# One modulated block: mLSTM and HGRN mixers, then a gated feed-forward

A Trainium2 kernel in Tile, and a series of changes to it. Each change is traced through the code, then its result is given.

The kernel first builds a modulation vector: each `mod(j)` loads a `wmod` tile into the two-slot `mr` pool and reduces it against `cb`, the Silu of `c` on every partition. `make_u` scales the transposed input by that modulation and splits it into high and low float32r parts; the input projection, in the order of `STAGES`, multiplies them by weight tiles split the same way in `wr`, `wh` and `wl`, three matmuls per product, into eight PSUM banks. The mLSTM and HGRN generators run between weight tiles, and the output projection, the normalisations and the gated feed-forward follow. Dependency tracking on tiles orders the engines, slots are shared by tag, and manual edges through `table` keep each Silu, Sigmoid, Exp or Ln behind the load of its activation table. Constants and the modulation results stay in `cst`, which has one slot per tag.

## The inputs

The reference program's inputs, by name, type and shape:

~~~text
x: float32 [1, 256, 2048]
c: float32 [1, 2048]
w_mod: float32 [1, 2048, 12288]
b_mod: float32 [1, 12288]
w_in: float32 [1, 2048, 7176]
conv_w: float32 [1, 4, 1024]
conv_b: float32 [1, 1024]
b_igate: float32 [1, 4]
b_fgate: float32 [1, 4]
mlstm_norm_w: float32 [1, 1024]
hgrn_norm_w: float32 [1, 1024]
lb_logits: float32 [1, 1024]
w_out: float32 [1, 2048, 2048]
ln1_g: float32 [1, 2048]
ln1_b: float32 [1, 2048]
w_gate: float32 [1, 2048, 5632]
w_up: float32 [1, 2048, 5632]
w_down: float32 [1, 5632, 2048]
ln2_g: float32 [1, 2048]
ln2_b: float32 [1, 2048]
~~~

## The kernel

This version passes the check below.

~~~python
import concourse.bass as bass
from concourse import mybir
F32 = mybir.dt.float32
F32R = mybir.dt.float32r
U8 = mybir.dt.uint8
AF = mybir.ActivationFunctionType
ALU = mybir.AluOpType
P = 128
T = 256
D = 2048
KT = D // P
DFF = 5632
FB = DFF // P
ALPHA = 2.0 ** 0.25
EPS = 1e-5
TINY = 2.0**-63
LOGMAX = 43.5
LEVELS = (2, 4, 8, 16, 32)
SECT = {"fq": 3080, "qk": 0, "i": 5128, "g": 6152, "v": 1024, "o": 2048}
ORDER = ("qk", "g", "i", "v")
def stages(*ends):
    out, done = [], {}
    for names, end in ends:
        for n in names.split():
            for i in range(1 if n == "fq" else 2):
                out.append((n, i, done.get((n, i), 0), end))
                done[n, i] = end
    return out
STAGES = stages(("fq qk g i v", 4), ("qk g i v", 8), ("fq qk g i v", 16), ("o", 16))
LAG = 0
FIRST = 34
MIX = (("qk g i", "first"), ("v", "second"), ("o", "p last n"))
NATIVE = ((), ())
PRI = dict(w=400, e=0, m=-200)
PK = {}
_at = 0
for _n, _w in (("bmod", 96), ("cw", 32), ("cb", 8), ("mn", 8), ("hn", 8), ("lb", 8), ("l1g", 16), ("l1b", 16), ("l2g", 16), ("l2b", 16), ("big", 1), ("bfg", 1), ("c", 16)):
    PK[_n] = (_at, _at + _w)
    _at += _w
NPK = _at
NCST = 320
NMK = 384
PE_SECT = ()
DVE_SECT = ()
RATE = (0.45, 0.4, 0.5)
CFG = dict(big=10, med=10, wr=4, mr=2, wh=5, wl=5, s5=4, t=3, cm=2)
def win_plan():
    plan = []
    def cols(s, i, k0, n):
        c0 = SECT[s] + 512 * i
        for k in range(k0, k0 + n, 4):
            if s in "iv":
                plan.extend([(k, 2, c0, 512), (k + 2, 2, c0, 512)])
            else:
                plan.extend([(k, 4, c0, 256), (k, 4, c0 + 256, 256)])
    for s, i, k0, k1 in STAGES:
        if s == "fq":
            for k in range(k0, k1):
                for c in range(2):
                    plan.append((k, 1, SECT["fq"] + 1024 * c, 1024))
        else:
            cols(s, i, k0, k1 - k0)
    return plan
def build(nc, tc, d):
    from contextlib import ExitStack
    with ExitStack() as ctx:
        cst = ctx.enter_context(tc.tile_pool(name="cst", bufs=1))
        wr = ctx.enter_context(tc.tile_pool(name="wr", bufs=CFG["wr"]))
        wh = ctx.enter_context(tc.tile_pool(name="wh", bufs=CFG["wh"]))
        wl = ctx.enter_context(tc.tile_pool(name="wl", bufs=CFG["wl"]))
        mr = ctx.enter_context(tc.tile_pool(name="mr", bufs=CFG["mr"]))
        big = ctx.enter_context(tc.tile_pool(name="big", bufs=CFG["big"]))
        med = ctx.enter_context(tc.tile_pool(name="med", bufs=CFG["med"]))
        sm = ctx.enter_context(tc.tile_pool(name="sm", bufs=2))
        psp = ctx.enter_context(tc.tile_pool(name="psp", bufs=8, space=bass.MemoryType.PSUM))
        cnt = [0]
        def A(dt=F32, n=2048, name="a"):
            cnt[0] += 1
            return big.tile([P, n], dt, tag="a", name=f"{name}{cnt[0]}")
        def M(n=1024, name="m", dt=F32):
            cnt[0] += 1
            return med.tile([P, n], dt, tag="m", name=f"{name}{cnt[0]}")
        def ps():
            cnt[0] += 1
            return psp.tile([P, 512], F32, tag="ps", name=f"ps{cnt[0]}")
        def S(n, tag, p=P, bufs=None, dt=F32):
            cnt[0] += 1
            kw = {} if bufs is None else {"bufs": bufs}
            return sm.tile([p, n], dt, tag=tag, name=f"{tag}{cnt[0]}", **kw)
        sets = {AF.Exp: "natural_log_exp_and_others", AF.Ln: "natural_log_exp_and_others", AF.Silu: "silu_and_others", AF.Sigmoid: "sigmoid_and_others"}
        table = {"set": None, "load": None, "used": []}
        order = mybir.DependencyInfo(mybir.DependencyClass.NoSync, mybir.DependencyReason.DATA)
        def use_set(f):
            if table["set"] == sets[f]:
                return
            load = nc.scalar.preload_act_table_set(sets[f]).ins
            for i in table["used"]:
                tc.add_manual_dep(load, i.name, order, reason="table")
            table.update(set=sets[f], load=load, used=[])
        def act(out, in_, f, **kw):
            if f in sets:
                use_set(f)
            i = nc.scalar.activation(out, in_, f, **kw).ins
            if f in sets:
                tc.add_manual_dep(i, table["load"].name, order, reason="table")
                table["used"].append(i)
            return i
        tt = nc.vector.tensor_tensor
        ts = nc.vector.tensor_scalar
        stt = nc.vector.scalar_tensor_tensor
        mm = nc.tensor.matmul
        cb = cst.tile([P, D], F32, name="cb")
        pk = cst.tile([P, NPK], F32, name="pk")
        nc.sync.dma_start(pk, d["pk"])
        kc = cst.tile([P, NCST], F32, name="kc")
        nc.sync.dma_start(kc[:, 0:128], d["kc"][:, 0:128])
        kr = cst.tile([P, 256], F32R, name="kr")
        mk = cst.tile([P, NMK], U8, name="mk")
        def pc(n, i=0, w=1):
            return pk[:, PK[n][0] + i : PK[n][0] + i + w]
        ident = kc[:, 0:128]
        eps = cst.tile([P, 1], F32, name="eps")
        nc.gpsimd.memset(eps, EPS)
        ones = {}
        for n in (128, 256):
            ones[n] = cst.tile([P, P], F32, name=f"ones{n}")
            nc.gpsimd.memset(ones[n], 1.0 / n)
        one = cst.tile([P, P], F32, name="one1")
        nc.gpsimd.memset(one, 1.0)
        ca = cst.tile([P, 16], F32, name="ca")
        act(ca, pc("c", 0, 16), AF.Silu)
        for b in range(4):
            o = ps()
            for j in range(4):
                nc.tensor.transpose(o[:, P * j : P * j + P], ca[:, 4 * b + j : 4 * b + j + 1].broadcast_to([P, P]), ident)
            if b % 2:
                nc.vector.tensor_copy(cb[:, 512 * b : 512 * b + 512], o)
            else:
                act(cb[:, 512 * b : 512 * b + 512], o, AF.Copy)
        init = cst.tile([P, 96], F32, name="init")
        nc.vector.tensor_copy(init, pc("bmod", 0, 96))
        for s in (1, 2, 4, 5):
            ts(init[:, 16 * s : 16 * s + 16], pc("bmod", 16 * s, 16), 1.0, None, ALU.add)
        modc = cst.tile([P, 96], F32, name="modc")
        def mod(j):
            t = mr.tile([P, D], F32, tag="m", name=f"m{j}")
            nc.gpsimd.dma_start(t, d["wmod"][j])
            table["mod"] = nc.vector.tensor_tensor_reduce(t, t, cb, 1.0, init[:, j : j + 1], ALU.mult, ALU.add, modc[:, j : j + 1]).ins
            yield
        def run(gen):
            for _ in gen:
                pass
        def mod_pe(i, s):
            acc = psp.tile([P, 512], F32, tag="ps", name=f"mp{s}")
            for k in range(KT):
                t = mr.tile([P, 2048], F32, tag="m", name=f"mk{s}_{k}")
                nc.sync.dma_start(t, d["wmk"][KT * i + k])
                for j in range(4):
                    mm(acc[32 * j : 32 * j + 32, :], ca[:, k : k + 1].broadcast_to([P, 32]), t[:, 512 * j : 512 * j + 512], start=k == 0, stop=k == KT - 1, tile_position=(0, 32 * j), skip_group_check=True)
                if k < KT - 1:
                    yield
            row = S(512, "s5", bufs=CFG["s5"])
            act(row, acc, AF.Copy)
            o = ps()
            for j in range(4):
                nc.tensor.transpose(o[:, P * j : P * j + P], row[:, P * j : P * j + P], ident)
            for j in range(4):
                c = slice(16 * s + j, 16 * s + 16, 4)
                tt(modc[:, c], o[:, P * j : P * j + P : 32], init[:, c], ALU.add)
            yield
        def col(s, k):
            return modc[:, 16 * s + k : 16 * s + k + 1]
        def wtile(src, n=2048, cut=1024):
            for a in range(0, n, cut):
                m = min(cut, n - a)
                cnt[0] += 1
                r = wr.tile([P, 1024], F32, tag="w", name=f"wr{cnt[0]}")
                nc.sync.dma_start(r[:, :m], src[a // cut][:, :m])
                h = wh.tile([P, 1024], F32R, tag="h", name=f"wh{cnt[0]}")
                l = wl.tile([P, 1024], F32R, tag="l", name=f"wl{cnt[0]}")
                with tc.high_priority(PRI["w"]):
                    act(h[:, :m], r[:, :m], AF.Copy)
                    tt(l[:, :m], r[:, :m], h[:, :m].bitcast(F32), ALU.subtract)
                yield h, l
        def wraw(src):
            for a in range(2):
                cnt[0] += 1
                r = wr.tile([P, 1024], F32, tag="w", name=f"wr{cnt[0]}")
                nc.sync.dma_start(r, src[a])
                yield r, None
        def gN(bank, w, nk, n, u, k0, first, last):
            for b in range(n // P):
                o = bank[:, b * T : b * T + T]
                for k in range(nk):
                    mm(o, w[:, k * n + b * P : k * n + b * P + P], kt(u, k0 + k), start=first and k == 0 and b == 0, stop=last and k == nk - 1, skip_group_check=True)
        def split(hi, lo, src):
            act(hi, src, AF.Copy)
            tt(lo, src, hi.bitcast(F32), ALU.subtract)
        def pair(n):
            return [A(F32R, name=f"{n}h{i}") for i in range(2)], [A(F32R, name=f"{n}l{i}") for i in range(2)]
        def kt(tiles, k):
            if len(tiles) > 2:
                return tiles[k]
            t = tiles[k // 8]
            return t[:, (k % 8) * T : (k % 8) * T + T]
        def gB(banks, h, l, nk, n, uh, ul, k0, first, last):
            for b in range(n // P):
                o = banks[b // 2][:, (b % 2) * T : (b % 2) * T + T]
                for k in range(nk):
                    wsl = slice(k * n + b * P, k * n + b * P + P)
                    st = first and k == 0 and b % 2 == 0
                    en = last and k == nk - 1
                    mm(o, h[:, wsl], kt(uh, k0 + k), start=st, stop=False, skip_group_check=True)
                    mm(o, h[:, wsl], kt(ul, k0 + k), start=False, stop=False, skip_group_check=True)
                    mm(o, l[:, wsl], kt(uh, k0 + k), start=False, stop=en, skip_group_check=True)
        def gA(banks, h, l, nk, n, uh, ul, k0, first, last):
            for t in range(2):
                o = banks[t][:, :n]
                for k in range(nk):
                    w = slice(k * n, k * n + n)
                    a = kt(uh, k0 + k)[:, t * P : t * P + P]
                    b = kt(ul, k0 + k)[:, t * P : t * P + P]
                    mm(o, a, h[:, w], start=first and k == 0, stop=False, skip_group_check=True)
                    mm(o, a, l[:, w], start=False, stop=False, skip_group_check=True)
                    mm(o, b, h[:, w], start=False, stop=last and k == nk - 1, skip_group_check=True)
        uh, ul = pair("u")
        xt = {}
        def make_u(k):
            u = S(T, "t", bufs=CFG["t"])
            if k % 4 == 0:
                xt["t"] = M(name="xT")
                if k:
                    nc.sync.dma_start(xt["t"], d["x"][k // 4])
            if k < 4:
                w = slice(k * T, k * T + T)
                nc.sync.dma_start(xt["t"][:, w], d["x"][0][:, w])
            act(u, xt["t"][:, (k % 4) * T : (k % 4) * T + T], AF.Identity, scale=col(1, k), bias=col(0, k))
            split(kt(uh, k), kt(ul, k), u)
        acc = {"q": A(name="q"), "f": A(name="f"), "i": A(name="i"), "g": A(name="g"), "qk": A(name="qk"), "v": A(name="v")}
        def evac(g, s, i, b):
            if s == "fq":
                o = acc["q" if i < 4 else "f"][:, (i % 4) * 512 : (i % 4) * 512 + 512]
            elif s in "iv":
                o = acc[s][:, i[1] * 1024 + i[0] * 512 : i[1] * 1024 + i[0] * 512 + 512]
            else:
                o = acc[s][:, i * 512 : i * 512 + 512]
            with tc.high_priority(PRI["e"]):
                if g == 0:
                    act(o, b, AF.Copy)
                else:
                    tt(o, b, o, ALU.add)
        wi = [0]
        def next_win():
            i = wi[0]
            wi[0] += 1
            return wtile(d["win"][i])
        lbt = S(32, "lbt", bufs=1)
        lb, oml = lbt[:, 16:24], lbt[:, 24:32]
        def lower_bound():
            e, pr = lbt[:, 0:8], lbt[:, 8:16]
            i = tt(e, pc("lb", 0, 8), pc("lb", 0, 8), ALU.subtract).ins
            tc.add_manual_dep(i, table["mod"].name, order, reason="late")
            act(e, e, AF.Exp)
            nc.vector.reciprocal(pr, e)
            tt(pr, pr, e, ALU.mult)
            tt(lb, pr, pr, ALU.subtract)
            ts(oml, lb, -1.0, 1.0, ALU.mult, ALU.add)
        todo = [k for k in range(KT) for _ in range(3)]
        def prep(n):
            while len(todo) > 3 * (KT - n):
                k = todo.pop(0)
                w = len(todo) % 3
                if w == 2:
                    run(mod(16 + k))
                elif w == 1:
                    run(mod(k))
                else:
                    make_u(k)
        def fq_part(k0, k1):
            banks = [ps() for _ in range(8)]
            for k in range(k0, k1):
                prep(k + 1)
                if k == 5:
                    nc.sync.dma_start(kc[:, 128:], d["kc"][:, 128:])
                    mf = M(NMK, name="mf")
                    nc.sync.dma_start(mf, d["mk"])
                    nc.vector.tensor_copy(mk, mf)
                    act(kr[:, 0:P], ident, AF.Copy)
                    act(kr[:, P:], kc[:, 192:320], AF.Copy)
                for c, (h, l) in enumerate(next_win()):
                    gB(banks[4 * c : 4 * c + 4], h, l, 1, 1024, uh, ul, k, k == k0, k == k1 - 1)
                    yield
            if k1 == KT:
                next(ga)
            for i in range(8):
                evac(k0, "fq", i, banks[i])
        def tile_part(s, i, k0, k1):
            banks = [ps(), ps()]
            prep(k1)
            for k in range(k0, k1, 4):
                for c, (h, l) in enumerate(next_win()):
                    if s in "iv":
                        gA(banks, h, l, 2, 512, uh, ul, k + 2 * c, k == k0 and c == 0, k == k1 - 4 and c == 1)
                    else:
                        gB(banks[c : c + 1], h, l, 4, 256, uh, ul, k, k == k0, k == k1 - 4)
                    yield
            for j in range(2):
                evac(k0, s, (i, j) if s in "iv" else 2 * i + j, banks[j])
        def part(s, i, k0, k1):
            return fq_part(k0, k1) if s == "fq" else tile_part(s, i, k0, k1)
        def work(st):
            return sum((k1 - k0) * (4 if s == "fq" else 1) for s, i, k0, k1 in st)
        gt = {}
        def gates():
            raw = M(576, name="wg")
            nc.sync.dma_start(raw, d["wg"])
            h = wh.tile([P, 1024], F32R, tag="h", name="wgh")[:, :576]
            l = wl.tile([P, 1024], F32R, tag="l", name="wgl")[:, :576]
            with tc.high_priority(PRI["w"]):
                split(h, l, raw)
            o = psp.tile([P, 512], F32, tag="ps", name="gps")
            for k in range(KT):
                w = slice(36 * k, 36 * k + 36)
                mm(o[:36, :T], h[:, w], kt(uh, k), start=k == 0, stop=False, skip_group_check=True)
                mm(o[:36, :T], h[:, w], kt(ul, k), start=False, stop=False, skip_group_check=True)
                mm(o[:36, :T], l[:, w], kt(uh, k), start=False, stop=k == KT - 1, skip_group_check=True)
            yield
            r0, r1 = M(name="grow")[:4], M(name="grow")[:4]
            row = lambda i: (r0 if i < 4 else r1)[:, (i % 4) * T : (i % 4) * T + T]
            act(row(0), o[:4, :T], AF.Identity, bias=pc("big")[:4])
            act(row(1), o[32:36, :T], AF.Identity, bias=pc("bfg")[32:36])
            act(row(2), row(1), AF.Abs)
            act(row(2), row(2), AF.Exp, scale=-1.0)
            act(row(2), row(2), AF.Ln, bias=1.0)
            stt(row(1), row(1), 0.0, row(2), ALU.min, ALU.subtract)
            nc.gpsimd.memset(row(3), 1.0)
            nc.vector.tensor_tensor_scan(row(4), row(3), row(1), 0.0, ALU.mult, ALU.add)
            tt(row(0), row(0), row(4), ALU.subtract)
            nc.vector.tensor_tensor_scan(row(5), row(3), row(0), 0.0, ALU.mult, ALU.max)
            tt(row(4), row(4), row(5), ALU.add)
            ts(row(6), row(5), -1.0, None, ALU.mult)
            ts(row(4), row(4), -LOGMAX, None, ALU.max)
            act(row(7), row(4), AF.Exp, scale=-1.0)
            yield
            o = ps()
            for t in range(2):
                nc.tensor.transpose(o[:, 4 * t : 4 * t + 4], row(0)[:, t * P : t * P + P], ident[:4, :4])
            a = S(8, "acol", bufs=1)
            act(a, o[:, :8], AF.Copy)
            gt["a"], gt["rows"] = a, r1[:, 2 * T : 4 * T]
            yield
        ga = gates()
        nf = max(n for n, st in enumerate(STAGES) if st[0] == "fq")
        head, tail = STAGES[: nf + 1], STAGES[nf + 1 :]
        start = work(head[:1])
        total = work(head) - LAG * 4
        done = 0
        for st in head:
            gen = part(*st)
            unit = work([st]) / (2 * (st[3] - st[2]) if st[0] == "fq" else (st[3] - st[2]) // 2)
            for _ in gen:
                done += unit
                if done > start:
                    prep(min(KT, head[0][3] + (KT - head[0][3]) * (done - start) / (total - start)))
            if done == start:
                lower_bound()
        def v3(t, h=8):
            return t.rearrange("p (h t) -> p h t", h=h)
        yy = {}
        def hgrn(hf):
            W = 1024
            hs = slice(hf * W, hf * W + W)
            q, f, gg, iv = acc["q"][:, hs], acc["f"][:, hs], acc["g"][:, hs], acc["i"]
            kk = M(name="kk")
            heads = [(4 * hf + h, slice(h * T, h * T + T)) for h in range(4)]
            act(q, q, AF.Silu)
            act(kk, f, AF.Sigmoid, scale=-1.0)
            for g, sl in heads:
                act(kk[:, sl], kk[:, sl], AF.Copy, scale=oml[:, g : g + 1])
            yield
            act(f, f, AF.Sigmoid)
            for g, sl in heads:
                act(f[:, sl], f[:, sl], AF.Identity, scale=oml[:, g : g + 1], bias=lb[:, g : g + 1])
            yield
            cm = S(512, "cm", bufs=CFG["cm"])
            def blocks(l, r):
                o = ps()
                for i in range(8):
                    for j in range(2):
                        c = slice(i * P + 64 * j, i * P + 64 * j + 64)
                        mm(o[64 * j : 64 * j + 64, 64 * i : 64 * i + 64], l[:, c], r[:, c], start=True, stop=True, tile_position=(0, 64 * j), skip_group_check=True)
                return o.rearrange("p (i t) -> p i t", t=64)
            def bc(ap):
                return ap.rearrange("p (o t) -> p o t", o=1).broadcast_to([P, 8, 64])
            c3 = cm.rearrange("p (i t) -> p i t", t=64)
            tt(c3, blocks(kk, q), bc(kc[:, 128:192]), ALU.mult)
            G = q
            tt(G, q, f, ALU.mult)
            AT = A4 = None
            for li, c in enumerate((1, 2, 4, 8, 16, 32, 64)):
                if c in (16, 32):
                    b3 = blocks(kk, G)
                    for a in range(0, P, 2 * c):
                        w = a % 64 + c
                        act(c3[a : a + c, :, w : w + c], b3[a : a + c, :, w : w + c], AF.Copy)
                elif c < 64:
                    nc.vector.copy_predicated(c3, bc(mk[:, 64 * li : 64 * li + 64]), blocks(kk, G))
                else:
                    o = ps()
                    for i in range(8):
                        a = i * P
                        mm(o[0:64, 64 * i : 64 * i + 64], kk[:, a : a + 64], G[:, a + 64 : a + 128], start=True, stop=True, skip_group_check=True)
                    for e in range(2):
                        act(A4[e][0:64, :, 0:3:2, 64:128], o[0:64, T * e : T * e + T].rearrange("p (h s t) -> p h s t", h=2, s=2), AF.Copy)
                n = W // (2 * c)
                d3 = f.rearrange("p (n two c) -> p n two c", two=2, c=c)[:, :, :, 0]
                k4 = kk.rearrange("p (n two c) -> p n two c", two=2, c=c)
                g4 = G.rearrange("p (n two c) -> p n two c", two=2, c=c)
                tt(k4[:, :, 0, :], k4[:, :, 0, :], d3[:, :, 1:2].broadcast_to([P, n, c]), ALU.mult)
                tt(g4[:, :, 1, :], g4[:, :, 1, :], d3[:, :, 0:1].broadcast_to([P, n, c]), ALU.mult)
                if c < 64:
                    tt(d3[:, :, 0], d3[:, :, 0], d3[:, :, 1], ALU.mult)
                yield
                if c == 32:
                    AT = [M(768, name="AT") for _ in range(2)]
                    A4 = [t.rearrange("p (h s t) -> p h s t", h=2, s=3) for t in AT]
                    c4 = cm.rearrange("p (g h s t) -> p g h s t", g=2, h=2, s=2)
                    for e in range(2):
                        nc.gpsimd.memset(AT[e], 0.0)
                        for j in range(2):
                            pr = slice(64 * j, 64 * j + 64)
                            act(A4[e][pr, :, 0:3:2, 64 * j : 64 * j + 64], c4[pr, e], AF.Copy)
            o = ps()
            for i in range(4):
                a = i * T
                mm(o[:, P * i : P * i + P], kk[:, a : a + P], G[:, a + P : a + T], start=True, stop=True, skip_group_check=True)
            for e in range(2):
                act(A4[e][:, :, 1, :], o[:, T * e : T * e + T].rearrange("p (h t) -> p h t", h=2), AF.Copy)
            yield
            for hp in range(2):
                o = ps()
                for j in range(2):
                    h = 2 * hp + j
                    vc = (4 * hf + h) * P
                    mm(o[:, j * T : j * T + T], iv[:, vc : vc + P], AT[hp][:, j * 384 : j * 384 + 256], start=j == 0, stop=False, skip_group_check=True)
                    mm(o[:, j * T + P : j * T + T], iv[:, 1024 + vc : 1024 + vc + P], AT[hp][:, j * 384 + 256 : j * 384 + 384], start=False, stop=True, skip_group_check=True)
                sq = S(512, "s5", bufs=CFG["s5"])
                act(sq, o, AF.Square)
                m = ps()
                mm(m, ones[128], sq, start=True, stop=True)
                rs = S(512, "s5", bufs=CFG["s5"])
                act(rs, m, AF.Ln, bias=eps)
                act(rs, rs, AF.Exp, scale=-0.5)
                tt(rs, o, rs, ALU.mult)
                for j in range(2):
                    h = 2 * hp + j
                    stt(q[:, h * T : h * T + T], rs[:, j * T : j * T + T], pc("hn", 4 * hf + h), gg[:, h * T : h * T + T], ALU.mult, ALU.mult)
                yield
        def conv():
            x = acc["qk"]
            for b in range(8):
                o = b * T
                y = S(T, "t", bufs=CFG["t"])
                act(y, x[:, o : o + T], AF.Identity, scale=pc("cw", 24 + b), bias=pc("cb", b))
                for j in (2, 1, 0):
                    s = 3 - j
                    stt(y[:, s:], x[:, o : o + T - s], pc("cw", 8 * j + b), y[:, s:], ALU.mult, ALU.add)
                act(x[:, o : o + T], y, AF.Silu)
                if b % 2:
                    yield
        def mlstm_p():
            qk = acc["qk"]
            gt["pr"] = [M(768, name="pr") for _ in range(2)]
            for h in range(4):
                q = qk[:, h * T : h * T + T]
                k = qk[:, 1024 + h * T : 1024 + h * T + T]
                pr = gt["pr"][h // 2][:, 384 * (h % 2) : 384 * (h % 2) + 384]
                bm = ps()
                mm(bm[:, :T], ident[:4, h : h + 1].broadcast_to([4, P]), gt["rows"][:, :T], start=True, stop=False, skip_group_check=True)
                mm(bm[:, T : T + P], ident[:4, h : h + 1].broadcast_to([4, P]), gt["rows"][:, P:T], start=False, stop=False, skip_group_check=True)
                mm(bm[:, 0:P], kr[:, 0:P], kr[:, P:], start=False, stop=False, skip_group_check=True)
                mm(bm[:, T : T + P], kr[:, 0:P], kr[:, P:], start=False, stop=True, skip_group_check=True)
                act(pr[:, 0:T], bm[:, 0:T], AF.Exp, bias=gt["a"][:, h : h + 1])
                act(pr[:, T:], bm[:, T : T + P], AF.Exp, bias=gt["a"][:, 4 + h : 5 + h])
                s = ps()
                mm(s[:, 0:T], k[:, 0:P], q, start=True, stop=True, skip_group_check=True)
                mm(s[:, T : T + P], k[:, P:T], q[:, P:T], start=True, stop=True, skip_group_check=True)
                stt(pr, s[:, :384], P ** -0.5, pr, ALU.mult, ALU.mult)
                yield
        def b2(ap):
            return ap.rearrange("p (o t) -> p o t", o=1).broadcast_to([P, 2, T])
        def d3(t):
            return t.rearrange("p (o t) -> p o t", o=2)
        def mlstm_n():
            gt["hm"] = acc["qk"]
            v8 = V.rearrange("p (n c) -> p n c", c=256)
            vs = S(8, "vs", bufs=1)
            for i in range(2):
                for n in (2 * i, 2 * i + 1, 4 + 2 * i, 5 + 2 * i):
                    act(v8[:, n], v8[:, n], AF.Copy, accum_out=vs[:, n : n + 1])
                    ts(vs[:, n : n + 1], vs[:, n : n + 1], -1.0 / 256, None, ALU.mult)
                    act(v8[:, n], v8[:, n], AF.Identity, bias=vs[:, n : n + 1])
                yield
            for h in range(4):
                pr = gt["pr"][h // 2][:, 384 * (h % 2) : 384 * (h % 2) + 384]
                hh = gt["hm"][:, 512 * h : 512 * h + 512]
                dn = ps()
                mm(dn[:, 0:T], one, pr[:, 0:T], start=True, stop=False, skip_group_check=True)
                mm(dn[:, P:T], one, pr[:, T : T + P], start=False, stop=True, skip_group_check=True)
                mm(dn[:, T:], ident[:4, h : h + 1].broadcast_to([4, P]), gt["rows"][:, T:], start=False, stop=True, skip_group_check=True)
                nm = ps()
                for j in range(2):
                    c = h * T + j * P
                    mm(nm[:, j * T : j * T + T], V[:, c : c + P], pr[:, 0:T], start=j == 0, stop=False, skip_group_check=True)
                    mm(nm[:, j * T + P : j * T + T], V[:, 1024 + c : 1024 + c + P], pr[:, T : T + P], start=False, stop=True, skip_group_check=True)
                em = S(512, "s5", bufs=CFG["s5"])
                ld, r2 = em[:, :T], em[:, T:]
                act(r2, dn[:, 0:T], AF.Abs)
                stt(r2, r2, TINY, dn[:, T:], ALU.max, ALU.max)
                act(ld, r2, AF.Ln)
                act(r2, ld, AF.Exp, scale=-2.0)
                sq = S(512, "s5", bufs=CFG["s5"])
                act(sq, nm, AF.Square)
                yield
                mm(dn[:, :T], ones[256], sq[:, :T], start=True, stop=False, skip_group_check=True)
                mm(dn[:, :T], ones[256], sq[:, T:], start=False, stop=True, skip_group_check=True)
                tt(r2, dn[:, :T], r2, ALU.mult)
                act(r2, r2, AF.Ln, bias=eps)
                stt(ld, ld, 2.0, r2, ALU.mult, ALU.add)
                act(ld, ld, AF.Exp, scale=-0.5)
                tt(d3(hh), d3(nm), b2(ld), ALU.mult)
                yield
        def hgrn_f():
            yy["h1"], yy["l1"] = A(F32R, name="yh"), A(F32R, name="yl")
            for i in range(0, 2048, 512):
                split(yy["h1"][:, i : i + 512], yy["l1"][:, i : i + 512], acc["q"][:, i : i + 512])
        def mlstm_f():
            yy["h0"], yy["l0"] = A(F32R, name="yh"), A(F32R, name="yl")
            for b in range(8):
                o = slice(b * T, b * T + T)
                stt(gt["hm"][:, o], gt["hm"][:, o], pc("mn", b), O[:, o], ALU.mult, ALU.mult)
                if b % 2:
                    o = slice(b * T - T, b * T + T)
                    split(yy["h0"][:, o], yy["l0"][:, o], gt["hm"][:, o])
        def step(gen):
            return next(gen, 0) is None
        from itertools import chain
        gt["x"] = 0
        order2 = list(range(32, 48)) + [j + k for k in range(KT) for j in (64, 48)]
        modq = (None for j in order2[:FIRST] for _ in mod(j))
        credit = [0.0]
        def mods_some(a):
            credit[0] += a
            while credit[0] >= 1:
                credit[0] -= 1
                next(modq, 0)
        def both(a, b):
            for _ in a:
                yield
                next(b, 0)
                yield
            yield from b
        ha, hb = hgrn(0), hgrn(1)
        def first():
            next(ha)
            yield
            next(ha)
            yield
            next(ga)
            yield
            next(hb)
            yield
            next(ha)
            yield
            next(hb)
            yield
            next(ga)
            yield
            for i in range(8):
                if i < 7:
                    next(ha)
                    yield
                next(hb)
                yield
        def second():
            yield from conv()
            act(acc["g"], acc["g"], AF.Silu)
            yield
        def last():
            for _ in chain(ha, hb):
                yield
        gens = {"first": (first(), 22), "second": (second(), 5), "last": (last(), 4), "p": (mlstm_p(), 4), "n": (mlstm_n(), 10)}
        PLAN = [(a.split(), chain(*[gens[x][0] for x in b.split()]), sum(gens[x][1] for x in b.split())) for a, b in MIX]
        V = acc["v"]
        for names, gen, n in PLAN:
            sts = [st for st in tail if st[0] in names]
            if names == ["o"]:
                acc["o"] = A(name="o") if "o" not in acc else acc["o"]
            steps = sum((st[3] - st[2]) // 2 for st in sts)
            c = 0.0
            for st in sts:
                for _ in part(*st):
                    c += n / steps
                    while c >= 1:
                        c -= 1
                        step(gen)
                    mods_some(RATE[1 if names == ["o"] else 0])
            run(gen)
        O = acc["o"]
        if sum(map(len, NATIVE)) < 8:
            hgrn_f()
        act(O, O, AF.Sigmoid)
        use_set(AF.Exp)
        mlstm_f()
        xt2 = [A(name="z") for _ in range(2)]
        z = xt2
        for t in range(2):
            nc.sync.dma_start(z[t], d["xr"][t])
        def bcast(s):
            o = A(name="bc")
            for c in range(4):
                bank = ps()
                for j in range(4):
                    nc.tensor.transpose(bank[:, P * j : P * j + P], col(s, 4 * c + j).broadcast_to([P, P]), ident)
                act(o[:, 512 * c : 512 * c + 512], bank, AF.Copy)
            return o
        def w1(src):
            cnt[0] += 1
            r = wr.tile([P, 1024], F32, tag="w", name=f"wr{cnt[0]}")
            nc.sync.dma_start(r, src)
            h = wh.tile([P, 1024], F32R, tag="h", name=f"wh{cnt[0]}")
            l = wl.tile([P, 1024], F32R, tag="l", name=f"wl{cnt[0]}")
            with tc.high_priority(PRI["w"]):
                act(h, r, AF.Copy)
                tt(l, r, h.bitcast(F32), ALU.subtract)
            return h, l
        def three(banks, h, l, a, b, first, last):
            for i, o in enumerate(banks):
                w = slice(512 * i, 512 * i + 512)
                mm(o, a, h[:, w], start=first, stop=False, skip_group_check=True)
                mm(o, b, h[:, w], start=False, stop=False, skip_group_check=True)
            for i, o in enumerate(banks):
                w = slice(512 * i, 512 * i + 512)
                mm(o, a, l[:, w], start=False, stop=last, skip_group_check=True)
        st = [S(24, f"st{t}", bufs=1) for t in range(2)]
        def resid(t, c, bank, gate, scale):
            w = slice(512 * c, 512 * c + 512)
            m = S(512, "s5", bufs=CFG["s5"])
            tt(m, bank, gate[:, w], ALU.mult)
            if scale is None:
                tt(z[t][:, w], z[t][:, w], m, ALU.add)
            else:
                stt(z[t][:, w], z[t][:, w], scale, m, ALU.mult, ALU.add)
        def stat(t, c):
            nc.vector.bn_stats(st[t][:, 6 * c : 6 * c + 6], z[t][:, 512 * c : 512 * c + 512])
        def norm(t):
            mv = S(4, f"mv{t}", bufs=1)
            nc.vector.bn_aggr(mv[:, 0:2], st[t])
            act(mv[:, 2:3], mv[:, 1:2], AF.Ln, bias=eps)
            table["var"] = act(mv[:, 3:4], mv[:, 2:3], AF.Exp, scale=-0.5)
            return mv[:, 0:1], mv[:, 3:4]
        G1 = bcast(2)
        yh = [yy["h0"], yy["h1"]]
        yl = [yy["l0"], yy["l1"]]
        def half(tiles, k, t):
            return tiles[k // 8][:, (k % 8) * T + t * P : (k % 8) * T + t * P + P]
        sc = cst.tile([P, 32], F32, name="sc")
        Ac, Bc = sc[:, 0:16], sc[:, 16:32]
        banks = {}
        for part in (1, 0):
            for c in range(4):
                if part:
                    banks[c] = [ps(), ps()]
                tiles = []
                skew = part == 0 and c == 3
                for p in range(4):
                    tiles.append(w1(d["wo"][16 * (1 - part) + 4 * c + p]))
                    mods_some(RATE[2])
                    if not skew:
                        for t in range(2):
                            for j in range(2):
                                k = 8 * part + 2 * p + j
                                w = slice(512 * j, 512 * j + 512)
                                three([banks[c][t]], tiles[-1][0][:, w], tiles[-1][1][:, w], half(yh, k, t), half(yl, k, t), part == 1 and k == 8, part == 0 and k == 7)
                if skew:
                    for t in range(2):
                        for p in range(4):
                            for j in range(2):
                                k = 2 * p + j
                                w = slice(512 * j, 512 * j + 512)
                                three([banks[c][t]], tiles[p][0][:, w], tiles[p][1][:, w], half(yh, k, t), half(yl, k, t), False, k == 7)
                if part == 0:
                    for t in range(2):
                        resid(t, c, banks[c][t], G1, ALPHA)
                        stat(t, c)
        run(modq)
        late = order2[FIRST:]
        def some(n):
            for _ in range(n):
                if late:
                    run(mod(late.pop(0)))
        def affine1(c):
            w = slice(4 * c, 4 * c + 4)
            tt(Ac[:, w], pc("l1g", 4 * c, 4), modc[:, 64 + 4 * c : 68 + 4 * c], ALU.mult)
            tt(Bc[:, w], pc("l1b", 4 * c, 4), modc[:, 64 + 4 * c : 68 + 4 * c], ALU.mult)
            tt(Bc[:, w], Bc[:, w], modc[:, 48 + 4 * c : 52 + 4 * c], ALU.add)
        affine1(0)
        affine1(1)
        u2h = [M(name="u2h", dt=F32R) for _ in range(4)]
        u2l = [M(name="u2l", dt=F32R) for _ in range(4)]
        def u2(tiles, k, t):
            return tiles[k // 4][:, (k % 4) * T + t * P : (k % 4) * T + t * P + P]
        def norm1(t):
            mu, rs = norm(t)
            for c in range(4):
                w = slice(512 * c, 512 * c + 512)
                ts(z[t][:, w], z[t][:, w], mu, rs, ALU.subtract, ALU.mult)
        zt = {}
        def turn(t, c):
            bank = ps()
            for j in range(4):
                nc.tensor.transpose(bank[:, P * j : P * j + P], z[t][:, 512 * c + P * j : 512 * c + P * j + P], ident)
            if c < 2:
                zt[t, c] = bank
                return
            if t == 0:
                zt[c] = M(name="zt")
            zt[t, c] = zt[c][:, 512 * t : 512 * t + 512]
            act(zt[t, c], bank, AF.Copy)
        def make_u2(t, c):
            u = S(512, "s5", bufs=CFG["s5"])
            for j in range(4):
                k = 4 * c + j
                w = slice(P * j, P * j + P)
                act(u[:, w], zt[t, c][:, w], AF.Identity, scale=Ac[:, k : k + 1], bias=Bc[:, k : k + 1])
            def part(x):
                return x[c].rearrange("p (k t) -> p k t", t=T)[:, :, t * P : t * P + P]
            u3 = u.rearrange("p (k t) -> p k t", t=P)
            act(part(u2h), u3, AF.Copy)
            tt(part(u2l), u3, part(u2h).bitcast(F32), ALU.subtract)
        NG = DFF // 512
        hid = {}
        rows = {}
        def spill(name):
            o = A(name="bc")
            nc.sync.dma_start(o, d[name].broadcast_to([P, D]))
            return o
        def swi(g, t, gate, up):
            s = S(512, "s5", bufs=CFG["s5"])
            act(s, gate, AF.Silu)
            tt(s, s, up, ALU.mult)
            rows[g, t] = s
        def flip(g):
            hd = A(F32R, name="hid")
            hid[g] = hd
            for b in range(2):
                bank = ps()
                for t in range(2):
                    for j in range(2):
                        nc.tensor.transpose(bank[:, j * T + t * P : j * T + t * P + P], rows[g, t][:, (2 * b + j) * P : (2 * b + j) * P + P], ident)
                w = slice(512 * b, 512 * b + 512)
                split(hd[:, w], hd[:, 1024 + 512 * b : 1536 + 512 * b], bank)
        def hslice(k, t, lo):
            a = 1024 * lo + (k % 4) * T + t * P
            return hid[k // 4][:, a : a + P]
        def ffn_in(gs):
            bk = {(g, t, i): ps() for t in range(2) for g in gs for i in range(2)}
            held = {}
            def block(k, t):
                for g in gs:
                    h, l = held[k, g]
                    three([bk[g, t, 0], bk[g, t, 1]], h, l, u2(u2h, k, t), u2(u2l, k, t), k == 0, k == KT - 1)
            return bk, held, block
        norm1(0)
        for c in range(4):
            turn(0, c)
            if c < 2:
                make_u2(0, c)
        norm1(1)
        use_set(AF.Silu)
        tc.add_manual_dep(table["load"], table["var"].name, order, reason="table")
        bk, held, block = ffn_in((0, 1))
        for k in range(2):
            for g in range(2):
                held[k, g] = w1(d["wf"][g * KT + k])
            block(k, 0)
        for c in range(4):
            turn(1, c)
            if c < 2:
                make_u2(1, c)
        for k in range(2):
            block(k, 1)
        for k in range(2, KT):
            for g in range(2):
                held[k, g] = w1(d["wf"][g * KT + k])
            for t in range(2):
                block(k, t)
            some(2)
            for c in (2, 3):
                if k == 4 * c - 4:
                    some(max(0, len(late) - 8 * (3 - c)))
                    affine1(c)
                    make_u2(0, c)
                    make_u2(1, c)
        pend = []
        for g in range(2):
            for t in range(2):
                swi(g, t, bk[g, t, 0], bk[g, t, 1])
            pend.append(g)
        Ag, Ab = spill("l1g"), spill("l1b")
        def affine(t, c):
            w = slice(512 * c, 512 * c + 512)
            stt(z[t][:, w], z[t][:, w], ALPHA, Ag[:, w], ALU.mult, ALU.mult)
            stt(z[t][:, w], Ab[:, w], ALPHA, z[t][:, w], ALU.mult, ALU.add)
        mods = list(range(80, 96))
        fix = [(t, c) for t in range(2) for c in range(4)]
        def up_to(gs):
            for g in gs:
                bk, held, block = ffn_in((g,))
                for k in range(KT):
                    held[k, g] = w1(d["wf"][g * KT + k])
                    for t in range(2):
                        block(k, t)
                    if k == 2:
                        while pend:
                            flip(pend.pop(0))
                    if k % 4 == 3 and mods:
                        run(mod(mods.pop(0)))
                    if k % 8 == 7 and fix:
                        affine(*fix.pop(0))
                for t in range(2):
                    swi(g, t, bk[g, t, 0], bk[g, t, 1])
                pend.append(g)
        def down(k0, k1, G, last):
            for c in range(4):
                bk = [ps(), ps()]
                held = {}
                skew = 8 if last and c == 3 else 0
                def pair(k, t):
                    for j in range(2):
                        w = slice(512 * j, 512 * j + 512)
                        three([bk[t]], held[k][0][:, w], held[k][1][:, w], hslice(k + j, t, 0), hslice(k + j, t, 1), k + j == k0, k + j == k1 - 1)
                for k in range(k0, k1, 2):
                    held[k] = w1(d["wd"][22 * c + k // 2])
                    if k < k1 - skew:
                        for t in range(2):
                            pair(k, t)
                    if k == k0 + 4:
                        while pend:
                            flip(pend.pop(0))
                for t in range(2):
                    for k in range(k1 - skew, k1, 2):
                        pair(k, t)
                    resid(t, c, bk[t], G, None)
                    if last:
                        stat(t, c)
                        if c == 3:
                            finish(t)
        def finish(t):
            mu, rs = norm(t)
            for c in range(4):
                w = slice(512 * c, 512 * c + 512)
                stt(z[t][:, w], z[t][:, w], mu, Lg[:, w], ALU.subtract, ALU.mult)
                stt(z[t][:, w], z[t][:, w], rs, Lb[:, w], ALU.mult, ALU.add)
                nc.sync.dma_start(d["out"][t][:, w], z[t][:, w])
        up_to(range(2, 6))
        G2 = bcast(5)
        down(0, 24, G2, False)
        up_to(range(6, NG))
        use_set(AF.Exp)
        Lg, Lb = spill("l2g"), spill("l2b")
        down(24, 44, G2, True)
def lay(x, c, w_mod, b_mod, w_in, conv_w, conv_b, b_igate, b_fgate, mlstm_norm_w, hgrn_norm_w, lb_logits, w_out, ln1_g, ln1_b, w_gate, w_up, w_down, ln2_g, ln2_b):
    import numpy as np
    def tile(w, k0, nk, c0, n):
        return w[k0 * P : (k0 + nk) * P, c0 : c0 + n].reshape(nk, P, n).transpose(1, 0, 2).reshape(P, nk * n)
    def cols(v):
        return v.reshape(-1, P).T
    def few(v, at):
        return np.concatenate([np.zeros((at, 1), np.float32), v.reshape(-1, 1), np.zeros((P - at - v.size, 1), np.float32)])
    wm, wi, wo, wg, wu, wd = w_mod[0], w_in[0], w_out[0], w_gate[0], w_up[0], w_down[0]
    a = {}
    a["wmod"] = np.ascontiguousarray(wm.T).reshape(96, P, D)
    a["wmk"] = np.concatenate([wm[:, s * D : s * D + D].reshape(KT, P, D) for s in PE_SECT] or [wm[:1, :1].reshape(1, 1, 1)])
    a["x"] = x[0].T.reshape(4, 4, P, T).transpose(0, 2, 1, 3).reshape(4, P, 1024)
    a["pk"] = np.concatenate(
        [cols(b_mod), cols(conv_w), cols(conv_b), cols(mlstm_norm_w), cols(hgrn_norm_w), cols(lb_logits), cols(ln1_g), cols(ln1_b), cols(ln2_g), cols(ln2_b), few(b_igate, 0), few(b_fgate, 32), cols(c)],
        axis=1,
    )
    pl = win_plan()
    a["win"] = np.stack([np.concatenate([tile(wi, *p), tile(wi, *q)], axis=1) for p, q in zip(pl[::2], pl[1::2])])
    z = np.zeros((D, 28), np.float32)
    a["wg"] = tile(np.concatenate([wi[:, 3072:3076], z, wi[:, 3076:3080]], axis=1), 0, KT, 0, 36)
    a["wo"] = np.stack([tile(wo, 8 * part + 2 * p, 2, 512 * i, 512) for part in (1, 0) for i in range(4) for p in range(4)])
    a["wf"] = np.stack([np.concatenate([tile(wg, k, 1, 512 * g, 512), tile(wu, k, 1, 512 * g, 512)], axis=1) for g in range(DFF // 512) for k in range(KT)])
    a["wd"] = np.stack([tile(wd, k, 2, 512 * c, 512) for c in range(4) for k in range(0, FB, 2)])
    a["xr"] = x[0].reshape(2, P, D)
    for n, v in (("l1g", ln1_g), ("l1b", ln1_b), ("l2g", ln2_g), ("l2b", ln2_b)):
        a[n] = v.reshape(1, D)
    kc = np.zeros((P, NCST), np.float32)
    s = np.arange(P)
    kc[:, 0:128] = np.eye(P)
    kc[:, 128:192] = (s[:, None] % 64) == np.arange(64)[None, :]
    kc[:, 192:320] = np.where(s[:, None] <= s[None, :], 0.0, -1e30)
    a["kc"] = kc
    mk = np.zeros((P, NMK), np.float32)
    for i, cc in enumerate((1, 2, 4, 8, 16, 32)):
        ss, t = (s % 64)[:, None], np.arange(64)[None, :]
        mk[:, 64 * i : 64 * i + 64] = (ss // (2 * cc) == t // (2 * cc)) & (ss % (2 * cc) < cc) & (t % (2 * cc) >= cc)
    a["mk"] = mk
    for k in ("win",):
        a[k] = a[k].reshape(-1, P, 2, 1024).transpose(0, 2, 1, 3)
    return {k: np.ascontiguousarray(v) for k, v in a.items()}
def kernel(**inputs):
    import numpy as np
    import concourse.bacc as bacc
    import concourse.tile as tile
    from concourse.bass_utils import run_bass_kernel_spmd as run
    arrays = lay(**{k: np.asarray(v) for k, v in inputs.items()})
    nc = bacc.Bacc("TRN2", target_bir_lowering=False, num_devices=1, dynamic_dma_scratch_size=1024)
    d = {k: nc.dram_tensor(f"in_{k}", v.shape, mybir.dt.from_np(v.dtype), kind="ExternalInput").ap() for k, v in arrays.items()}
    d["out"] = nc.dram_tensor("out_0", (2, P, D), F32, kind="ExternalOutput").ap()
    with tile.TileContext(nc) as tc:
        build(nc, tc, d)
    r = run(nc, [{f"in_{k}": v for k, v in arrays.items()}], core_ids=[0])
    o = r.results[0]["out_0"]
    return np.ascontiguousarray(o.reshape(1, T, D))
~~~

## The check

Each version is built for the chip and then run in the instruction-level simulator with its race detector on. The run must end, and the outputs must be finite and agree with the reference within bounds. A version can fail by a data race (a PSUM bank conflict among them), a semaphore race, a deadlock, NaN or inf, wrong values, a read of memory that it has not written, or a refusal by the build. The simulator fills memory that was never written with NaN and refuses most reads of bytes that still belong to an earlier tile. Tile gives a tile its slot at its first write; tiles of one tag take their slots in the order in which the code first writes them, while other ready work may be reordered; a deadlock over slots is found when the kernel is built.

## Change 1, to the kernel above

~~~diff
--- before.py
+++ after.py
@@ -170,24 +170,20 @@
             yield
         def col(s, k):
             return modc[:, 16 * s + k : 16 * s + k + 1]
-        def wtile(src, n=2048, cut=1024):
-            for a in range(0, n, cut):
-                m = min(cut, n - a)
-                cnt[0] += 1
-                r = wr.tile([P, 1024], F32, tag="w", name=f"wr{cnt[0]}")
-                nc.sync.dma_start(r[:, :m], src[a // cut][:, :m])
-                h = wh.tile([P, 1024], F32R, tag="h", name=f"wh{cnt[0]}")
-                l = wl.tile([P, 1024], F32R, tag="l", name=f"wl{cnt[0]}")
-                with tc.high_priority(PRI["w"]):
-                    act(h[:, :m], r[:, :m], AF.Copy)
-                    tt(l[:, :m], r[:, :m], h[:, :m].bitcast(F32), ALU.subtract)
-                yield h, l
-        def wraw(src):
-            for a in range(2):
-                cnt[0] += 1
-                r = wr.tile([P, 1024], F32, tag="w", name=f"wr{cnt[0]}")
-                nc.sync.dma_start(r, src[a])
-                yield r, None
+        def wide(*srcs):
+            cnt[0] += 1
+            n = 1024 * len(srcs)
+            r = wr.tile([P, 2048], F32, tag="w", name=f"wr{cnt[0]}")
+            for i, src in enumerate(srcs):
+                nc.sync.dma_start(r[:, 1024 * i : 1024 * i + 1024], src)
+            h = wh.tile([P, 2048], F32R, tag="h", name=f"wh{cnt[0]}")
+            l = wl.tile([P, 2048], F32R, tag="l", name=f"wl{cnt[0]}")
+            with tc.high_priority(PRI["w"]):
+                act(h[:, :n], r[:, :n], AF.Copy)
+                tt(l[:, :n], r[:, :n], h[:, :n].bitcast(F32), ALU.subtract)
+            return [(h[:, 1024 * i : 1024 * i + 1024], l[:, 1024 * i : 1024 * i + 1024]) for i in range(len(srcs))]
+        def wtile(src):
+            yield from wide(src[0], src[1])
         def gN(bank, w, nk, n, u, k0, first, last):
             for b in range(n // P):
                 o = bank[:, b * T : b * T + T]
@@ -229,11 +225,7 @@
             u = S(T, "t", bufs=CFG["t"])
             if k % 4 == 0:
                 xt["t"] = M(name="xT")
-                if k:
-                    nc.sync.dma_start(xt["t"], d["x"][k // 4])
-            if k < 4:
-                w = slice(k * T, k * T + T)
-                nc.sync.dma_start(xt["t"][:, w], d["x"][0][:, w])
+                nc.sync.dma_start(xt["t"], d["x"][k // 4])
             act(u, xt["t"][:, (k % 4) * T : (k % 4) * T + T], AF.Identity, scale=col(1, k), bias=col(0, k))
             split(kt(uh, k), kt(ul, k), u)
         acc = {"q": A(name="q"), "f": A(name="f"), "i": A(name="i"), "g": A(name="g"), "qk": A(name="qk"), "v": A(name="v")}
~~~

The change replaces `wtile`'s 1024-column tiles and splits with one 2048-column tile per window, made by the new `wide`, drops the unused `wraw`, and loads each `xT` group in one DMA. Two things are to be checked: whether every slot of `wr`, `wh` and `wl`, at its tag's largest tile, fits in SBUF beside the other pools, and whether each pair yielded by `wtile` holds the columns `gA` and `gB` index.

`wide` makes `r`, `h` and `l` with 2048 four-byte columns, 8 KiB per partition, under the tags `w`, `h` and `l`. `w1` keeps `[P, 1024]` tiles under those tags, and `gates` under `h` and `l`, but tiles of one tag share slots sized to the largest. `CFG` still has `wr=4`, `wh=5`, `wl=5`, so these pools take 32 + 40 + 40 = 112 KiB, where 1024 columns took 56. `mr` takes 2 × 8 = 16 KiB, `big` 10 × 8 = 80 KiB, and `cst` just over 14 KiB, 8 of it `cb`.

The six pools opened before `med` therefore hold 222 KiB. The Trainium skill's page "SBUF — State Buffer" gives 224 KiB active per partition, before any scratch. `med` needs 10 × 4 = 40 KiB and finds less than 2.

Pair `i` from `wide` is columns `1024 * i : 1024 * i + 1024`, filled from `src[i]`. `gB` indexes up to 1 × 1024 or 4 × 256 columns and `gA` up to 2 × 512, so every index stays inside its pair. The columns agree, but the memory for `med` does not exist.

Verdict: the build refuses it.

Result: the version was refused by the build.

~~~text
ValueError: Not enough space for pool "med" with 40 kb per partition, max_allocated=0 in MemoryType.SB. There was 0.78125 kb per partition left
  Pool allocated at kernel.py:73
  line 916, in kernel: build(nc, tc, d)
  line 66, in build: with ExitStack() as ctx:
~~~

## Change 2, to the kernel above

~~~diff
--- before.py
+++ after.py
@@ -110,10 +110,10 @@
         stt = nc.vector.scalar_tensor_tensor
         mm = nc.tensor.matmul
         cb = cst.tile([P, D], F32, name="cb")
+        nc.sync.dma_start(cb, d["c"].broadcast_to([P, D]))
         pk = cst.tile([P, NPK], F32, name="pk")
         nc.sync.dma_start(pk, d["pk"])
         kc = cst.tile([P, NCST], F32, name="kc")
-        nc.sync.dma_start(kc[:, 0:128], d["kc"][:, 0:128])
         kr = cst.tile([P, 256], F32R, name="kr")
         mk = cst.tile([P, NMK], U8, name="mk")
         def pc(n, i=0, w=1):
@@ -127,24 +127,19 @@
             nc.gpsimd.memset(ones[n], 1.0 / n)
         one = cst.tile([P, P], F32, name="one1")
         nc.gpsimd.memset(one, 1.0)
-        ca = cst.tile([P, 16], F32, name="ca")
-        act(ca, pc("c", 0, 16), AF.Silu)
-        for b in range(4):
-            o = ps()
-            for j in range(4):
-                nc.tensor.transpose(o[:, P * j : P * j + P], ca[:, 4 * b + j : 4 * b + j + 1].broadcast_to([P, P]), ident)
-            if b % 2:
-                nc.vector.tensor_copy(cb[:, 512 * b : 512 * b + 512], o)
-            else:
-                act(cb[:, 512 * b : 512 * b + 512], o, AF.Copy)
+        for i in range(2):
+            o = cb[:, 1024 * i : 1024 * i + 1024]
+            act(o, o, AF.Silu)
         init = cst.tile([P, 96], F32, name="init")
         nc.vector.tensor_copy(init, pc("bmod", 0, 96))
         for s in (1, 2, 4, 5):
             ts(init[:, 16 * s : 16 * s + 16], pc("bmod", 16 * s, 16), 1.0, None, ALU.add)
+        ca = cst.tile([P, 16], F32, name="ca")
+        act(ca, pc("c", 0, 16), AF.Silu)
         modc = cst.tile([P, 96], F32, name="modc")
         def mod(j):
             t = mr.tile([P, D], F32, tag="m", name=f"m{j}")
-            nc.gpsimd.dma_start(t, d["wmod"][j])
+            nc.sync.dma_start(t, d["wmod"][j])
             table["mod"] = nc.vector.tensor_tensor_reduce(t, t, cb, 1.0, init[:, j : j + 1], ALU.mult, ALU.add, modc[:, j : j + 1]).ins
             yield
         def run(gen):
@@ -170,24 +165,20 @@
             yield
         def col(s, k):
             return modc[:, 16 * s + k : 16 * s + k + 1]
-        def wtile(src, n=2048, cut=1024):
-            for a in range(0, n, cut):
-                m = min(cut, n - a)
-                cnt[0] += 1
-                r = wr.tile([P, 1024], F32, tag="w", name=f"wr{cnt[0]}")
-                nc.sync.dma_start(r[:, :m], src[a // cut][:, :m])
-                h = wh.tile([P, 1024], F32R, tag="h", name=f"wh{cnt[0]}")
-                l = wl.tile([P, 1024], F32R, tag="l", name=f"wl{cnt[0]}")
-                with tc.high_priority(PRI["w"]):
-                    act(h[:, :m], r[:, :m], AF.Copy)
-                    tt(l[:, :m], r[:, :m], h[:, :m].bitcast(F32), ALU.subtract)
-                yield h, l
-        def wraw(src):
-            for a in range(2):
-                cnt[0] += 1
-                r = wr.tile([P, 1024], F32, tag="w", name=f"wr{cnt[0]}")
-                nc.sync.dma_start(r, src[a])
-                yield r, None
+        def wide(*srcs):
+            cnt[0] += 1
+            n = 1024 * len(srcs)
+            r = wr.tile([P, 2048], F32, tag="w", name=f"wr{cnt[0]}")
+            for i, src in enumerate(srcs):
+                nc.sync.dma_start(r[:, 1024 * i : 1024 * i + 1024], src)
+            h = wh.tile([P, 2048], F32R, tag="h", name=f"wh{cnt[0]}")
+            l = wl.tile([P, 2048], F32R, tag="l", name=f"wl{cnt[0]}")
+            with tc.high_priority(PRI["w"]):
+                act(h[:, :n], r[:, :n], AF.Copy)
+                tt(l[:, :n], r[:, :n], h[:, :n].bitcast(F32), ALU.subtract)
+            return [(h[:, 1024 * i : 1024 * i + 1024], l[:, 1024 * i : 1024 * i + 1024]) for i in range(len(srcs))]
+        def wtile(src):
+            yield from wide(src[0], src[1])
         def gN(bank, w, nk, n, u, k0, first, last):
             for b in range(n // P):
                 o = bank[:, b * T : b * T + T]
@@ -229,11 +220,7 @@
             u = S(T, "t", bufs=CFG["t"])
             if k % 4 == 0:
                 xt["t"] = M(name="xT")
-                if k:
-                    nc.sync.dma_start(xt["t"], d["x"][k // 4])
-            if k < 4:
-                w = slice(k * T, k * T + T)
-                nc.sync.dma_start(xt["t"][:, w], d["x"][0][:, w])
+                nc.sync.dma_start(xt["t"], d["x"][k // 4])
             act(u, xt["t"][:, (k % 4) * T : (k % 4) * T + T], AF.Identity, scale=col(1, k), bias=col(0, k))
             split(kt(uh, k), kt(ul, k), u)
         acc = {"q": A(name="q"), "f": A(name="f"), "i": A(name="i"), "g": A(name="g"), "qk": A(name="qk"), "v": A(name="v")}
@@ -258,8 +245,7 @@
         lb, oml = lbt[:, 16:24], lbt[:, 24:32]
         def lower_bound():
             e, pr = lbt[:, 0:8], lbt[:, 8:16]
-            i = tt(e, pc("lb", 0, 8), pc("lb", 0, 8), ALU.subtract).ins
-            tc.add_manual_dep(i, table["mod"].name, order, reason="late")
+            tt(e, pc("lb", 0, 8), pc("lb", 0, 8), ALU.subtract)
             act(e, e, AF.Exp)
             nc.vector.reciprocal(pr, e)
             tt(pr, pr, e, ALU.mult)
@@ -280,8 +266,8 @@
             banks = [ps() for _ in range(8)]
             for k in range(k0, k1):
                 prep(k + 1)
-                if k == 5:
-                    nc.sync.dma_start(kc[:, 128:], d["kc"][:, 128:])
+                if k == 3:
+                    nc.sync.dma_start(kc, d["kc"])
                     mf = M(NMK, name="mf")
                     nc.sync.dma_start(mf, d["mk"])
                     nc.vector.tensor_copy(mk, mf)
@@ -791,8 +777,7 @@
         for k in range(2):
             block(k, 1)
         for k in range(2, KT):
-            for g in range(2):
-                held[k, g] = w1(d["wf"][g * KT + k])
+            held[k, 0], held[k, 1] = wide(*[d["wf"][g * KT + k] for g in range(2)])
             for t in range(2):
                 block(k, t)
             some(2)
@@ -880,6 +865,7 @@
         return np.concatenate([np.zeros((at, 1), np.float32), v.reshape(-1, 1), np.zeros((P - at - v.size, 1), np.float32)])
     wm, wi, wo, wg, wu, wd = w_mod[0], w_in[0], w_out[0], w_gate[0], w_up[0], w_down[0]
     a = {}
+    a["c"] = c.reshape(1, D)
     a["wmod"] = np.ascontiguousarray(wm.T).reshape(96, P, D)
     a["wmk"] = np.concatenate([wm[:, s * D : s * D + D].reshape(KT, P, D) for s in PE_SECT] or [wm[:1, :1].reshape(1, 1, 1)])
     a["x"] = x[0].T.reshape(4, 4, P, T).transpose(0, 2, 1, 3).reshape(4, P, 1024)
~~~

The change fills `cb` by a broadcast DMA and Silu, moves the `kc` load to `k == 3`, puts `wmod` on `nc.sync`, widens weight tiles through `wide`, and drops `lower_bound`'s manual dependency. Two things are to be checked: whether every reader of `ident` and `kc` follows the load in `fq_part`, and whether the pools, with 2048-column slots in `wr`, `wh` and `wl`, fit in SBUF.

`fq` is the first entry of `STAGES`, with `k` from 0 to 3, so `nc.sync.dma_start(kc, d["kc"])` is traced once, at `k == 3`. The transposes that built `cb` from `ident` are gone. The two copies into `kr` stand just below the load, and the transposes in `gates`, the masks in `hgrn` and the readers in `mlstm_p`, `mlstm_n`, `bcast`, `turn` and `flip` are traced later. Each is a read after that write, so the constants are in order.

`wide` makes `[P, 2048]` tiles of 8 KiB per partition under tags `w`, `h` and `l`. The tiles of `w1` and `gates` share those slots, which take the larger size. With `wr=4`, `wh=5`, `wl=5` the three pools need 32 + 40 + 40 = 112 KiB. `mr` adds 16, `big` adds 80, and `cst`, with `cb` at 8, adds just over 14. That is 222 KiB of the 224 that the Trainium skill's page "SBUF — State Buffer" states per partition. `med` is opened next with 10 × 4 = 40 KiB, and under 2 KiB remains for it.

Verdict: the build refuses it.

Result: the version was refused by the build.

~~~text
ValueError: Not enough space for pool "med" with 40 kb per partition, max_allocated=0 in MemoryType.SB. There was 0.78125 kb per partition left
  Pool allocated at kernel.py:73
  line 910, in kernel: build(nc, tc, d)
  line 66, in build: with ExitStack() as ctx:
~~~

## Change 3, to the kernel above

~~~diff
--- before.py
+++ after.py
@@ -141,10 +141,12 @@
         nc.vector.tensor_copy(init, pc("bmod", 0, 96))
         for s in (1, 2, 4, 5):
             ts(init[:, 16 * s : 16 * s + 16], pc("bmod", 16 * s, 16), 1.0, None, ALU.add)
+        ca = cst.tile([P, 16], F32, name="ca")
+        act(ca, pc("c", 0, 16), AF.Silu)
         modc = cst.tile([P, 96], F32, name="modc")
         def mod(j):
             t = mr.tile([P, D], F32, tag="m", name=f"m{j}")
-            nc.gpsimd.dma_start(t, d["wmod"][j])
+            nc.sync.dma_start(t, d["wmod"][j])
             table["mod"] = nc.vector.tensor_tensor_reduce(t, t, cb, 1.0, init[:, j : j + 1], ALU.mult, ALU.add, modc[:, j : j + 1]).ins
             yield
         def run(gen):
~~~

The change allocates and fills a second tile named `ca` in the `cst` pool after `init`, and issues the `wmod` loads from `nc.sync` instead of `nc.gpsimd`. Two things are to be checked: whether the second `ca` is written only after the transposes that build `cb` have read the first, and whether `wmod` loads waiting for an `mr` slot on `nc.sync` leave every load they depend on able to proceed.

Both `ca` tiles carry one variable name and one `name`, in `cst` with `bufs=1`, so they share one slot of 64 bytes. The first is written by `act(ca, pc("c", 0, 16), AF.Silu)` and read by 4 × 4 = 16 transposes into four of the eight `ps` banks. Those transposes need `ca`, `ident` and a bank, nothing of the second tile. The second write takes the slot at the first tile's release, which depends on all 16 readers. It stores the same Silu, with `table["set"]` already `silu_and_others`, so the order holds.

`mr` has two slots. The third `wmod` load waits for the first tile's release, hence for its `tensor_tensor_reduce`, which reads `t`, `cb` and `init`. Those need that tile's own earlier load and the `pk` and `kc[:, 0:128]` loads, and the last two take no `mr` slot. The third load stands behind all of them, and each later load repeats the step. The copy is F32 to F32; the Trainium skill's page "DMA: Bandwidth & Descriptors" reserves casts and accumulation for the GpSimd queue and names Sync for a simple load.

Verdict: it passes the check.

Result: the version passed the check.

## Change 4, to the kernel above

~~~diff
--- before.py
+++ after.py
@@ -280,8 +280,8 @@
             banks = [ps() for _ in range(8)]
             for k in range(k0, k1):
                 prep(k + 1)
-                if k == 5:
-                    nc.sync.dma_start(kc[:, 128:], d["kc"][:, 128:])
+                if k == 3:
+                    nc.sync.dma_start(kc, d["kc"])
                     mf = M(NMK, name="mf")
                     nc.sync.dma_start(mf, d["mk"])
                     nc.vector.tensor_copy(mk, mf)
@@ -880,6 +880,7 @@
         return np.concatenate([np.zeros((at, 1), np.float32), v.reshape(-1, 1), np.zeros((P - at - v.size, 1), np.float32)])
     wm, wi, wo, wg, wu, wd = w_mod[0], w_in[0], w_out[0], w_gate[0], w_up[0], w_down[0]
     a = {}
+    a["c"] = c.reshape(1, D)
     a["wmod"] = np.ascontiguousarray(wm.T).reshape(96, P, D)
     a["wmk"] = np.concatenate([wm[:, s * D : s * D + D].reshape(KT, P, D) for s in PE_SECT] or [wm[:1, :1].reshape(1, 1, 1)])
     a["x"] = x[0].T.reshape(4, 4, P, T).transpose(0, 2, 1, 3).reshape(4, P, 1024)
~~~

The change moves the mask and constant loads in `fq_part` from `k == 5` to `k == 3`, loads all of `kc` there instead of its later columns, and adds an input `c`. Two things are to be checked: whether the second write of `kc[:, 0:128]` is ordered against every reader of `ident`, and whether `mf` gets a `med` slot at its new place among the `M` tiles.

`kc` is one tile, and its columns 0 to 127 are now written twice: by the early load and by `nc.sync.dma_start(kc, d["kc"])`. Between the writes, the 16 transposes that fill `cb` read `ident`. The second load is a write after those reads and after the first write, and both kinds of dependency are tracked on the tile. The transposes wait only for `ca`, the first load and a `ps` bank, so they finish without the second load. `act(kr[:, 0:P], ident, AF.Copy)` and the later transposes read after it and find the same identity matrix.

`fq` opens `STAGES` with `k` from 0 to 3, so `k == 3` occurs once. By then `prep(k + 1)` has traced `make_u(0)` to `make_u(3)`, which make one `M` tile, `xT`, at `k % 4 == 0`. `mf` is the second of the ten `med` slots and waits for nobody. `nc.vector.tensor_copy(mk, mf)` is its only reader, and it needs only the `mf` load, so the slot is released. The added `c` array of `D` values merely becomes one more input tensor.

Verdict: it passes the check.

Result: the version passed the check.

## Change 5, on top of change 4

~~~diff
--- before.py
+++ after.py
@@ -110,10 +110,10 @@
         stt = nc.vector.scalar_tensor_tensor
         mm = nc.tensor.matmul
         cb = cst.tile([P, D], F32, name="cb")
+        nc.sync.dma_start(cb, d["c"].broadcast_to([P, D]))
         pk = cst.tile([P, NPK], F32, name="pk")
         nc.sync.dma_start(pk, d["pk"])
         kc = cst.tile([P, NCST], F32, name="kc")
-        nc.sync.dma_start(kc[:, 0:128], d["kc"][:, 0:128])
         kr = cst.tile([P, 256], F32R, name="kr")
         mk = cst.tile([P, NMK], U8, name="mk")
         def pc(n, i=0, w=1):
@@ -127,24 +127,19 @@
             nc.gpsimd.memset(ones[n], 1.0 / n)
         one = cst.tile([P, P], F32, name="one1")
         nc.gpsimd.memset(one, 1.0)
-        ca = cst.tile([P, 16], F32, name="ca")
-        act(ca, pc("c", 0, 16), AF.Silu)
-        for b in range(4):
-            o = ps()
-            for j in range(4):
-                nc.tensor.transpose(o[:, P * j : P * j + P], ca[:, 4 * b + j : 4 * b + j + 1].broadcast_to([P, P]), ident)
-            if b % 2:
-                nc.vector.tensor_copy(cb[:, 512 * b : 512 * b + 512], o)
-            else:
-                act(cb[:, 512 * b : 512 * b + 512], o, AF.Copy)
+        for i in range(2):
+            o = cb[:, 1024 * i : 1024 * i + 1024]
+            act(o, o, AF.Silu)
         init = cst.tile([P, 96], F32, name="init")
         nc.vector.tensor_copy(init, pc("bmod", 0, 96))
         for s in (1, 2, 4, 5):
             ts(init[:, 16 * s : 16 * s + 16], pc("bmod", 16 * s, 16), 1.0, None, ALU.add)
+        ca = cst.tile([P, 16], F32, name="ca")
+        act(ca, pc("c", 0, 16), AF.Silu)
         modc = cst.tile([P, 96], F32, name="modc")
         def mod(j):
             t = mr.tile([P, D], F32, tag="m", name=f"m{j}")
-            nc.gpsimd.dma_start(t, d["wmod"][j])
+            nc.sync.dma_start(t, d["wmod"][j])
             table["mod"] = nc.vector.tensor_tensor_reduce(t, t, cb, 1.0, init[:, j : j + 1], ALU.mult, ALU.add, modc[:, j : j + 1]).ins
             yield
         def run(gen):
@@ -229,11 +224,7 @@
             u = S(T, "t", bufs=CFG["t"])
             if k % 4 == 0:
                 xt["t"] = M(name="xT")
-                if k:
-                    nc.sync.dma_start(xt["t"], d["x"][k // 4])
-            if k < 4:
-                w = slice(k * T, k * T + T)
-                nc.sync.dma_start(xt["t"][:, w], d["x"][0][:, w])
+                nc.sync.dma_start(xt["t"], d["x"][k // 4])
             act(u, xt["t"][:, (k % 4) * T : (k % 4) * T + T], AF.Identity, scale=col(1, k), bias=col(0, k))
             split(kt(uh, k), kt(ul, k), u)
         acc = {"q": A(name="q"), "f": A(name="f"), "i": A(name="i"), "g": A(name="g"), "qk": A(name="qk"), "v": A(name="v")}
@@ -258,8 +249,7 @@
         lb, oml = lbt[:, 16:24], lbt[:, 24:32]
         def lower_bound():
             e, pr = lbt[:, 0:8], lbt[:, 8:16]
-            i = tt(e, pc("lb", 0, 8), pc("lb", 0, 8), ALU.subtract).ins
-            tc.add_manual_dep(i, table["mod"].name, order, reason="late")
+            tt(e, pc("lb", 0, 8), pc("lb", 0, 8), ALU.subtract)
             act(e, e, AF.Exp)
             nc.vector.reciprocal(pr, e)
             tt(pr, pr, e, ALU.mult)
~~~

The change fills `cb` by a broadcast DMA of `c` and an in-place Silu, removes the early `kc` load, moves `wmod` to `nc.sync`, loads `xT` groups whole, and drops `lower_bound`'s manual dependency. Two things are to be checked: whether `lower_bound`'s Exp runs with its own activation table loaded, and whether every reader of `ident` comes after the `kc` load in `fq_part`.

Three Silu calls, two on halves of `cb` and one on `ca`, leave `table["set"]` at `silu_and_others` and stand in `table["used"]`. In `lower_bound`, `act(e, e, AF.Exp)` calls `use_set`, which issues the `natural_log_exp_and_others` load with an edge behind each of those three, then puts the Exp behind that load. The next `use_set` for another table places its load behind the Exp. The removed edge tied only the subtraction to `table["mod"]`; the subtraction reads `pk`, whose load still precedes it. Exp therefore runs between its own load and the next.

In the version it starts from, `kc` is already loaded whole at `k == 3` of the first `fq` stage, the first entry of `STAGES`. The diff removes the transposes that read `ident` before that point. `make_u`, `mod` and `gB`, which run up to `k == 3`, read no part of `kc`. The copies into `kr` follow the load in the same branch, and the transposes in `gates`, `bcast`, `turn` and `flip` and the matmuls in `mlstm_p` and `mlstm_n` are traced later, so every reader depends on this one write.

Verdict: it passes the check.

Result: the version passed the check.
